# A change to a kernel

A Trainium2 kernel in Tile for eight cores. Each change is traced through the code before it is run; then its result is given, and at the end why.

## The inputs

From the reference program:

~~~python
D_MODEL = 1024
BATCH = 1
SEQ = 256
DEPTH = 4
N_MIXERS = 3
D_FF = 2816
CONV_WIDTH = 3
POOL_WINDOWS = (2, 4, 8, 16)
POOL_GROUPS = len(POOL_WINDOWS)
POOL_CH = D_MODEL // POOL_GROUPS
HEAD_DIM = 64
N_HEADS = D_MODEL // HEAD_DIM
N_KV_HEADS = 2
GQA_GROUP = N_HEADS // N_KV_HEADS
WINDOW = 128
BLOCK = 128
NUM_BUCKETS = 32
MAX_EXACT = NUM_BUCKETS // 2
MAX_DISTANCE = 128
EPS = 1e-6
N_A = (DEPTH + 2) // 3
N_B = (DEPTH + 1) // 3
N_C = DEPTH // 3
kernel_name = "interleaved_hybrid_conv_pool_swa_macaron"
_drawn_inputs = setup_float32
def setup_float32(seed: int = 0) -> dict:
    key = jax.random.key(0)
    ks = iter(jax.random.split(key, 32))
    def nrm(shape, scale):
        return jax.random.normal(next(ks), shape, jnp.float32) * scale
    def gain(shape):
        return 1.0 + nrm(shape, 0.1)
    qkv_w = (N_HEADS + 2 * N_KV_HEADS) * HEAD_DIM
    return {
        "x": nrm((BATCH, SEQ, D_MODEL), 1.0),
        "ffn1_norm": gain((DEPTH, D_MODEL)),
        "ffn1_w_in": nrm((DEPTH, D_MODEL, 2 * D_FF), D_MODEL ** -0.5),
        "ffn1_w_out": nrm((DEPTH, D_FF, D_MODEL), D_FF ** -0.5),
        "mix_norm": gain((DEPTH, D_MODEL)),
        "ffn2_norm": gain((DEPTH, D_MODEL)),
        "ffn2_w_in": nrm((DEPTH, D_MODEL, 2 * D_FF), D_MODEL ** -0.5),
        "ffn2_w_out": nrm((DEPTH, D_FF, D_MODEL), D_FF ** -0.5),
        "conv_w_in": nrm((N_A, D_MODEL, 3 * D_MODEL), D_MODEL ** -0.5),
        "conv_w": nrm((N_A, CONV_WIDTH, D_MODEL), CONV_WIDTH ** -0.5),
        "conv_w_out": nrm((N_A, D_MODEL, D_MODEL), D_MODEL ** -0.5),
        "pool_w": nrm((N_B, POOL_GROUPS, POOL_CH, POOL_CH), POOL_CH ** -0.5),
        "pool_b": nrm((N_B, D_MODEL), 0.02),
        "pool_scale": 0.5 + nrm((N_B, D_MODEL), 0.05),
        "attn_w_qkv": nrm((N_C, D_MODEL, qkv_w), D_MODEL ** -0.5),
        "attn_b_qkv": nrm((N_C, qkv_w), 0.02),
        "attn_q_norm": gain((N_C, HEAD_DIM)),
        "attn_k_norm": gain((N_C, HEAD_DIM)),
        "attn_sinks": nrm((N_C, N_HEADS), 0.5),
        "attn_w_o": nrm((N_C, N_HEADS * HEAD_DIM, D_MODEL), (N_HEADS * HEAD_DIM) ** -0.5),
        "attn_b_o": nrm((N_C, D_MODEL), 0.02),
        "rel_bias": nrm((NUM_BUCKETS, N_HEADS), 0.5),
    }
def setup_float32(seed=0):
    import zlib
    import numpy as np
    out = dict(_drawn_inputs(seed))
    spreads = {}
    factors = {'pool_b': 5.934,
     'attn_b_qkv': 3.533,
     'attn_q_norm': 3.162,
     'attn_k_norm': 3.825,
     'attn_sinks': 25.051,
     'attn_b_o': 3.751}
    for name, (base, spread) in spreads.items():
        noise = np.random.default_rng([zlib.crc32(name.encode()), seed]).standard_normal(out[name].shape)
        drawn = base * np.exp(spread * noise) if base else spread * noise
        out[name] = __import__('jax').numpy.asarray(drawn.astype(out[name].dtype))
    for name, factor in factors.items():
        out[name] = (out[name] * factor).astype(out[name].dtype)
    return out
def setup_inputs():
    return {k: jnp.asarray(v).astype(jnp.bfloat16) for k, v in setup_float32(0).items()}
~~~

## The kernel

This version passes the check below. Parts that the changes do not touch are left out, as marked.

~~~python
import math
import numpy as np
from concourse import bass, mybir
BF = mybir.dt.bfloat16
F32 = mybir.dt.float32
AF = mybir.ActivationFunctionType
ALU = mybir.AluOpType
CORES = ("core_a", "core_b", "hbm")
NT = 128
FS = 352
EPS = 1e-6
NWB = 5
SDT = F32
WINS = (2, 4, 8, 16)
def input_shard_spec():
    return {
        "x": (None, None, CORES),
        "ffn1_norm": (None, CORES),
        "mix_norm": (None, CORES),
        "ffn2_norm": (None, CORES),
        "ffn1_w_out": (None, CORES, None),
        "ffn2_w_out": (None, CORES, None),
        "conv_w": (None, None, CORES),
# ... lines 24 to 37 left out
def _tables():
    ident = np.eye(128, dtype=np.float32)
    t = np.arange(128)
    bands = np.zeros((4, 128, 3, 128), np.float32)
    for g, w in enumerate(WINS):
        src, dst = t[:, None], t[None, :]
        own = ((src <= dst) & (src > dst - w)).astype(np.float32)
        prev = (src - 128 > dst - w).astype(np.float32)
        cnt = np.minimum(t + 1, w).astype(np.float32)[None, :]
        bands[g, :, 0] = own / cnt - ident
        bands[g, :, 1] = own / w - ident
        bands[g, :, 2] = prev / w
    d = np.arange(384) - 127
    ok = (d >= 0) & (d < 128)
    onehot = np.zeros((32, 384), np.float32)
    b = _buckets(np.clip(d, 0, 127))
# ... lines 54 to 59 stand in the diff
    G = [list(range(8))]
    ident_np, bands_np, onehot_np, mask_np = _tables()
    ident_d = nc.inline_tensor(ident_np, name="t_ident")
# ... lines 63 to 69 stand in the diff
        wpool = st.enter_context(tc.sbuf_pool(name="wts", bufs=1))
        xpool = st.enter_context(tc.sbuf_pool(name="xch", bufs=1))
        apool = st.enter_context(tc.sbuf_pool(name="act", bufs=2))
# ... lines 73 to 91 stand in the diff
        nc.vector.memset(negh[:], -0.5)
        ones8 = cpool.tile([8, 1], F32, name="ones8")
        nc.vector.memset(ones8[:], 1.0 / 1024.0)
# ... lines 95 to 122 stand in the diff
            wo = wpool.tile([128, 8, 128], BF, name=f"cwo{j}")
            for b in (1, 2, 0):
                for k in range(0, 8, 2):
                    nc.sync.dma_start(
                        out=wi[:, b, k:k + 2],
                        in_=ins["conv_w_in"][j, k * 128:(k + 2) * 128, bass.ds(pid * 128 + b * 1024, 128)].rearrange("(k p) c -> p k c", p=128))
            for k in range(0, 8, 2):
                nc.sync.dma_start(out=wo[:, k:k + 2], in_=ins["conv_w_out"][j, k * 128:(k + 2) * 128].rearrange("(k p) c -> p k c", p=128))
            conv_w[j] = (wi, wo)
        P, A = {}, {}
        def raw(name, shape, src, eng=None):
            b = cpool.tile(shape, BF, name=name + "_b")
            (eng or nc.sync).dma_start(out=b[:], in_=src)
# ... lines 136 to 144 stand in the diff
            A["sink_b"] = raw("sink", [128, 2], ins["attn_sinks"][:, :].to_broadcast([128, 2]))
            A["rb_b"] = raw("rb", [32, 2], ins["rel_bias"][:, :])
            gq_b = cpool.tile([128, 2], BF, name="gq_b")
            for h in range(2):
                nc.sync.dma_start(out=gq_b[h * 64:h * 64 + 64, 0:1], in_=ins["attn_q_norm"].rearrange("o p -> p o"))
                nc.sync.dma_start(out=gq_b[h * 64:h * 64 + 64, 1:2], in_=ins["attn_k_norm"].rearrange("o p -> p o"))
            A["gq_b"] = gq_b
            bqkv = ins["attn_b_qkv"]
            ba_b = cpool.tile([128, 256], BF, name="ba_b")
            nc.sync.dma_start(out=ba_b[:, 0:128], in_=bqkv[:, bass.ds(pid * 128, 128)].to_broadcast([128, 128]))
            nc.sync.dma_start(out=ba_b[:, 128:192], in_=bqkv[:, bass.ds(kof + 1024, 64)].to_broadcast([128, 64]))
            nc.sync.dma_start(out=ba_b[:, 192:256], in_=bqkv[:, bass.ds(kof + 1152, 64)].to_broadcast([128, 64]))
            A["ba_b"] = ba_b
            oh_f = cpool.tile([32, 384], F32, name="oh_f")
            nc.sync.dma_start(out=oh_f[:], in_=onehot_d[:, :])
            mk = cpool.tile([2, 384], F32, name="mk")
            nc.sync.dma_start(out=mk[:], in_=mask_d[:, :])
            A["oh_f"], A["mk"] = oh_f, mk
            band = cpool.tile([128, 3, 128], F32, name="band")
            nc.sync.dma_start(out=band[:], in_=bands_d[bass.ds(pid // 2, 1)].rearrange("o p k c -> p (o k) c"))
            A["band"] = band
        def load_pool():
            P["w"] = wpool.tile([128, 2, 128], BF, name="plw")
            nc.sync.dma_start(out=P["w"][:], in_=ins["pool_w"][0, 0].rearrange("(k p) c -> p k c", p=128))
        def load_attn():
            wqkv = ins["attn_w_qkv"]
            kof = pid // 4 * 64
            wa = wpool.tile([128, 8, 256], BF, name="awqkv")
            wo = wpool.tile([128, 8, 128], BF, name="awo")
            for k in range(0, 8, 2):
                ks = slice(k * 128, k * 128 + 256)
                nc.sync.dma_start(out=wa[:, k:k + 2, 0:128], in_=wqkv[0, ks, bass.ds(pid * 128, 128)].rearrange("(k p) c -> p k c", p=128))
                nc.sync.dma_start(out=wa[:, k:k + 2, 128:192], in_=wqkv[0, ks, bass.ds(kof + 1024, 64)].rearrange("(k p) c -> p k c", p=128))
                nc.sync.dma_start(out=wa[:, k:k + 2, 192:256], in_=wqkv[0, ks, bass.ds(kof + 1152, 64)].rearrange("(k p) c -> p k c", p=128))
            for k in range(0, 8, 2):
                nc.sync.dma_start(out=wo[:, k:k + 2], in_=ins["attn_w_o"][0, k * 128:k * 128 + 256].rearrange("(k p) c -> p k c", p=128))
            A.update(wa=wa, wo=wo)
            A["kT"] = cpool.tile([128, 2, 128], SDT, name="kT")
            A["v"] = cpool.tile([128, 2, 64], BF, name="vtok")
        def f32copy(name, b):
# ... lines 185 to 210 stand in the diff
            bias = cpool.tile([128, 2, 256], F32, name="bias")
            nc.vector.tensor_copy(bias[:], A["brev"][:, :, ::-1])
            A["bias"] = bias
        ev = [[xpool.tile([128, 8, NT], BF, name=f"ev{s}{b}") for b in range(2)] for s in range(2)]
        rv = [[xpool.tile([128, 8, NT], BF, name=f"rv{s}{b}") for b in range(2)] for s in range(2)]
        ssv = [[xpool.tile([8, NT], F32, name=f"ssv{s}{b}") for b in range(2)] for s in range(2)]
        fin = [xpool.tile([128, 8, NT], BF, name=f"fin{s}") for s in range(2)]
        shared = [t[:] for l in ev + rv + ssv for t in l] + [t[:] for t in fin]
        bufs = {"ev": ev, "rv": rv, "ss": ssv}
        cnt = {}
        def nxt(kind, s):
# ... lines 222 to 240 stand in the diff
        zbuf = {}
        pidv = nc.vector.partition_id()
        with tc.collective(replica_groups=G, shared_outs=shared, sems=80) as cc, \
                tc.manual_schedule(engines={mybir.EngineType.PE, mybir.EngineType.DVE, mybir.EngineType.Activation, mybir.EngineType.Pool}):
            semi = iter(cc.sems)
            def bcast(dst, src, **kw):
                sem = next(semi)
                inc = cc.remote_dma_broadcast_einops(dst, src, remote_sem=sem, **kw)
                cc.wait_inc(sem, inc, acquire=[dst])
            def pow_half(o, i):
                e = negh[:, :1] if o.shape[1] == 1 else negh[:, :1].to_broadcast([128, o.shape[1]])
                nc.gpsimd.tensor_tensor(o, i, e, ALU.pow)
            def gather(s, t):
# ... lines 254 to 282 stand in the diff
                nc.tensor.matmul(mp[:], sslot[s][:], ones8[:], start=True, stop=True)
                t = apool.tile([128, 1], F32, name="rm", tag="rm")
                nc.vector.tensor_copy(t[:], mp[:])
# ... lines 286 to 292 stand in the diff
                def up(c):
                    w = 128 if c < 2 else 96
                    gp = psum.tile([128, 2, 128], F32, name="gp", tag="gu", bufs=3)
                    for k in range(8):
                        nc.tensor.matmul(gp[:, :, :w], h[s][:, k, :], win[:, k, :, c * 128:c * 128 + w], start=k == 0, stop=k == 7)
                    gps.append(gp)
                def act(c):
                    w = 128 if c < 2 else 96
                    r, gp = rcol[s], gps[c]
                    sg = apool.tile([128, 128], F32, name="sg", tag="sg", bufs=4)
                    nc.scalar.activation(sg[:, :w], gp[:, 0, :w], AF.Silu, scale=r[:])
                    gg = apool.tile([128, 128], BF, name="g", tag="g", bufs=4)
                    nc.vector.scalar_tensor_tensor(gg[:, :w], gp[:, 1, :w], r[:], sg[:, :w], ALU.mult, ALU.mult)
                    gs.append(gg)
                def down(c):
# ... lines 308 to 341 stand in the diff
                    for k in range(8):
                        nc.tensor.matmul(zp[:], half[:], dst[:, k, :], start=False, stop=k == 7)
                    xo = apool.tile([128, NT], BF, name="xo", tag="yb")
# ... lines 345 to 359 stand in the diff
                    nc.tensor.matmul(zp[:], w[:, k, :], h[s][:, k, :], start=k == 0, stop=k == 7)
                return zp
            def conv(s, j, g, gn):
                wi, wo = conv_w[j]
                cw = A["cw"]
                if s == 0:
                    zb = cpool.tile([128, 2 + 2 * NT], F32, name=f"zb{j}")
                    nc.vector.memset(zb[:, 0:2], 0.0)
                    zbuf[j] = zb
                zb = zbuf[j]
                cp = psum.tile([128, 3, NT], F32, name="cp", tag="gu", bufs=3)
                def mm(b):
                    for k in range(8):
# ... lines 373 to 407 stand in the diff
                up = psum.tile([128, NT], F32, name="utp", tag="gu", bufs=3)
# ... lines 409 to 418 stand in the diff
                    nc.tensor.matmul(zp[:], u[:], band[:, 0, :], start=True, stop=True)
# ... lines 420 to 432 stand in the diff
                qk = psum.tile([128, 256], F32, name="qk", tag="gu", bufs=3)
# ... lines 434 to 499 stand in the diff
                        nc.tensor.matmul(op[hh * 64:hh * 64 + 64, :], A["v"][:, kb, :], pts[:, hh * nk + kb, :], start=kb == 0, stop=kb == nk - 1)
# ... lines 501 to 515 stand in the diff
                tp = psum.tile([128, NT], BF, name="xt", tag="tr", bufs=1)
                nc.tensor.transpose(tp[:], xin[s][:], ident[:])
                xs = apool.tile([128, NT], BF, name="xs", tag="xs", bufs=4)
                nc.vector.tensor_scalar(xs[:], tp[:], gcol(0, 0), None, ALU.mult)
                gather(s, xs[:])
                xn = apool.tile([128, NT], F32, name="xn", tag=f"xn{s}", bufs=2)
                nc.vector.tensor_copy(xn[:], tp[:])
# ... lines 523 to 545 stand in the diff
                        yield from conv(s, i // 3, gcol(i, 2), gn)
                    elif i == 1:
                        hooks((i, "pool", s))
                        yield from poolmix(s, gcol(i, 2), gn)
# ... lines 550 to 567 stand in the diff
~~~

## The check

Each version is built for the chip and then run in the instruction-level simulator with its race detector on. The run must end, and the outputs must be finite and agree with the reference within bounds. A version can fail by a data race, a semaphore race, a deadlock, NaN or inf, wrong values, a read of memory that it has not written, or a refusal by the build. The simulator fills memory that was never written with NaN and refuses most reads of bytes that still belong to an earlier tile. Tile gives a tile its slot at its first write; tiles of one tag take their slots in the order in which the code first writes them, while other ready work may be reordered; a deadlock over slots is found when the kernel is built.

## Change 1, to the kernel above

~~~diff
--- before.py
+++ after.py
@@ -54,6 +54,58 @@
     onehot[b[ok], np.arange(384)[ok]] = 1.0
     maskrow = np.where(ok, 0.0, -1e30).astype(np.float32)
     return ident, bands, onehot, np.stack([maskrow, maskrow])
+GATH = {2: 2.0, 1: 0.2}
+SEG = {
+    "start": [(0.2, {})],
+    "ffn": [(1.05, GATH), (1.05, {}), (0.8, {}), (0.07, {2: 0.7}), (0.6, {1: 0.35, 3: 1.0}), (0.6, {3: 0.9}), (0.52, {}),
+            (0.5, {1: 2.3}), (0.07, {1: 1.0})],
+    "ffn_last": [(1.05, GATH), (1.05, {}), (0.8, {}), (0.07, {2: 0.7}), (0.6, {1: 0.35, 3: 1.0}), (0.6, {3: 0.9}), (0.52, {}),
+                 (0.5, {1: 2.3})],
+    "conv": [(1.05, GATH), (0.55, {}), (0.22, {1: 0.8}), (0.53, {1: 4.0}), (0.07, {1: 1.0})],
+    "pool": [(0.25, {2: 2.4, 1: 1.3}), (0.4, {1: 1.4}), (0.07, {1: 1.0})],
+    "attn": [(1.1, GATH), (0.44, {1: 3.4}), (0.85, {1: 0.75}), (0.2, {1: 3.6}), (0.2, {1: 0.55}), (0.53, {1: 2.0}),
+             (0.07, {1: 1.0})],
+}
+STAGES = ["start", "ffn", "conv", "ffn", "ffn", "pool", "ffn", "ffn", "attn", "ffn", "ffn", "conv", "ffn_last"]
+def _merge_order():
+    segs = [g for st in STAGES for g in SEG[st]]
+    n = len(segs)
+    def ready(i, ends):
+        r = 0.0
+        for k, lat in segs[i][1].items():
+            if k <= i:
+                r = max(r, ends[-k] + lat)
+        return r
+    layer = {(0, 0): [(0.0, 0.0, (0.0,) * 3, (0.0,) * 3, None)]}
+    for _ in range(2 * n):
+        new = {}
+        for (a, b), states in layer.items():
+            for stt in states:
+                _, t, ea, eb, path = stt
+                for h in range(2):
+                    i = (a, b)[h]
+                    if i >= n or (h == 1 and b + 2 > a and a < n):
+                        continue
+                    e = (ea, eb)[h]
+                    end = max(t, ready(i, e)) + segs[i][0]
+                    e = e[1:] + (end,)
+                    na, nb = (e, eb) if h == 0 else (ea, e)
+                    key = (a + 1 - h, b + h)
+                    sc = end
+                    for q, ee in ((key[0], na), (key[1], nb)):
+                        if q < n:
+                            sc += 0.4 * max(0.0, ready(q, ee) - end)
+                    new.setdefault(key, []).append((sc, end, na, nb, (path, h)))
+        layer = {}
+        for key, v in new.items():
+            v.sort(key=lambda z: z[0])
+            layer[key] = v[:12]
+    _, t, _, _, path = min(layer[n, n], key=lambda z: z[1])
+    order = []
+    while path:
+        path, h = path
+        order.append(h)
+    return order[::-1], n
 def kernel(tc, ins, outs):
     nc = tc.nc
     out = outs[0]
@@ -63,7 +115,6 @@
     bands_d = nc.inline_tensor(bands_np, name="t_bands")
     onehot_d = nc.inline_tensor(onehot_np, name="t_onehot")
     mask_d = nc.inline_tensor(mask_np, name="t_mask")
-    pid = nc.sync.partition_id()
     from contextlib import ExitStack
     with ExitStack() as st:
         cpool = st.enter_context(tc.sbuf_pool(name="const", bufs=1))
@@ -73,19 +124,19 @@
         psum = st.enter_context(tc.psum_pool(name="ps", bufs=1))
         dpool = st.enter_context(tc.tile_pool(name="dr", bufs=1, space=bass.MemoryType.DRAM))
         xin = [cpool.tile([128, 128], BF, name=f"xin{s}") for s in range(2)]
-        for s in range(2):
-            nc.scalar.dma_start(out=xin[s][:], in_=ins["x"][0, s * 128:(s + 1) * 128, :])
+        nc.sync.dma_start(out=xin[0][:], in_=ins["x"][0, 0:128, :])
         ident_f = cpool.tile([128, 128], F32, name="ident_f")
         nc.sync.dma_start(out=ident_f[:], in_=ident_d[:, :])
+        gains = cpool.tile([128, 3, 4], BF, name="gains")
+        norms = ("ffn1_norm", "mix_norm", "ffn2_norm")
+        nc.sync.dma_start(out=gains[:, 0, :], in_=ins[norms[0]].rearrange("l p -> p l"))
+        nc.sync.dma_start(out=xin[1][:], in_=ins["x"][0, 128:256, :])
         ident = cpool.tile([128, 128], BF, name="ident")
         nc.vector.tensor_copy(ident[:], ident_f[:])
         half = cpool.tile([128, 128], BF, name="half")
         nc.vector.tensor_scalar(half[:], ident_f[:], 0.5, None, ALU.mult)
-        gains = cpool.tile([128, 3, 4], BF, name="gains")
-        for j, nm in enumerate(("ffn1_norm", "mix_norm", "ffn2_norm")):
-            nc.sync.dma_start(out=gains[:, j, :], in_=ins[nm].rearrange("l p -> p l"))
         gain = cpool.tile([128, 3, 4], F32, name="gain")
-        nc.vector.tensor_copy(gain[:], gains[:])
+        nc.vector.tensor_copy(gain[:, 0], gains[:, 0])
         ones_c = cpool.tile([128, 1], BF, name="ones_c")
         nc.vector.memset(ones_c[:], 1.0)
         negh = cpool.tile([128, 1], F32, name="negh")
@@ -95,28 +146,32 @@
         ones_f = cpool.tile([128, 128], F32, name="ones_f")
         nc.vector.memset(ones_f[:], 1.0)
         ffn_w = {}
-        def load_ffn(i, j):
-            nm = "ffn1" if j == 0 else "ffn2"
-            n = len(ffn_w)
-            if n < NWB:
-                win = wpool.tile([128, 8, 2, FS], BF, name=f"win{n}")
-                wout = wpool.tile([128, 3, 1024], BF, name=f"wout{n}")
-            else:
-                win, wout = list(ffn_w.values())[n - NWB]
-            src = ins[f"{nm}_w_in"]
-            kc = 2 if n == 0 else 1
+        def load_win(i, j, win, kc):
+            src = ins["ffn1_w_in" if j == 0 else "ffn2_w_in"]
             for k in range(0, 8, kc):
                 for gu in range(2):
                     nc.sync.dma_start(
                         out=win[:, k:k + kc, gu, :],
                         in_=src[i, k * 128:(k + kc) * 128, bass.ds(pid * FS + gu * 2816, FS)]
                         .rearrange("(k p) c -> p k c", p=128))
-            so = ins[f"{nm}_w_out"]
+        def load_wout(i, j, wout, cuts):
+            so = ins["ffn1_w_out" if j == 0 else "ffn2_w_out"]
             for c in range(3):
                 kk = 128 if c < 2 else 96
-                for lo, hi in ((0, 352), (352, 704), (704, 1024)):
+                for lo, hi in zip(cuts[:-1], cuts[1:]):
                     nc.sync.dma_start(out=wout[:kk, c, lo:hi], in_=so[i, c * 128:c * 128 + kk, lo:hi])
-            ffn_w[i, j] = (win, wout)
+        def ffn_bufs(i, j):
+            n = len(ffn_w)
+            if n < NWB:
+                w = (wpool.tile([128, 8, 2, FS], BF, name=f"win{n}"), wpool.tile([128, 3, 1024], BF, name=f"wout{n}"))
+            else:
+                w = list(ffn_w.values())[n - NWB]
+            ffn_w[i, j] = w
+            return w
+        def load_ffn(i, j):
+            win, wout = ffn_bufs(i, j)
+            load_win(i, j, win, 1)
+            load_wout(i, j, wout, (0, 352, 704, 1024))
         conv_w = {}
         def load_conv(j):
             wi = wpool.tile([128, 3, 8, 128], BF, name=f"cwi{j}")
@@ -136,9 +191,6 @@
             return b
         def load_small():
             kof = pid // 4 * 64
-            A["cw_b"] = cpool.tile([128, 2, 3], BF, name="cw_b")
-            for j in range(2):
-                nc.sync.dma_start(out=A["cw_b"][:, j], in_=ins["conv_w"][j].rearrange("w p -> p w"))
             A["pb_b"] = raw("pb", [128, 1], ins["pool_b"].rearrange("o p -> p o"))
             A["ps_b"] = raw("psc", [128, 1], ins["pool_scale"].rearrange("o p -> p o"))
             A["bo_b"] = raw("abo", [128, 1], ins["attn_b_o"].rearrange("o p -> p o"))
@@ -185,26 +237,50 @@
             f = cpool.tile(list(b.shape), F32, name=name)
             nc.vector.tensor_copy(f[:], b[:])
             return f
+        def load_cw():
+            A["cw_b"] = cpool.tile([128, 2, 3], BF, name="cw_b")
+            for j in range(2):
+                nc.sync.dma_start(out=A["cw_b"][:, j], in_=ins["conv_w"][j].rearrange("w p -> p w"))
+            for j in (1, 2):
+                nc.sync.dma_start(out=gains[:, j, :], in_=ins[norms[j]].rearrange("l p -> p l"))
+        def prep0():
+            A["cw"] = f32copy("cw", A["cw_b"])
         def prep1():
-            A["cw"] = f32copy("cw", A["cw_b"])
             P["b"], P["s"] = f32copy("pbf", A["pb_b"]), f32copy("psf", A["ps_b"])
+            P["sb"] = cpool.tile([128, 1], F32, name="psb")
+            nc.vector.tensor_tensor(P["sb"][:], P["b"][:], P["s"][:], ALU.mult)
+            P["sg"] = cpool.tile([128, 1], F32, name="psg")
+            nc.vector.tensor_tensor(P["sg"][:], P["s"][:], gain[:, 2, 1:2], ALU.mult)
+            P["sbg"] = cpool.tile([128, 1], F32, name="psbg")
+            nc.vector.tensor_tensor(P["sbg"][:], P["sb"][:], gain[:, 2, 1:2], ALU.mult)
             A["bo"] = f32copy("abof", A["bo_b"])
+            A["bog"] = cpool.tile([128, 1], F32, name="abog")
+            nc.vector.tensor_tensor(A["bog"][:], A["bo"][:], gain[:, 2, 2:3], ALU.mult)
             A["ba"] = f32copy("baf", A["ba_b"])
-            A["sink"] = f32copy("sinkf", A["sink_b"])
+            nsink = cpool.tile([128, 2], F32, name="nsink")
+            nc.vector.tensor_scalar(nsink[:], A["sink_b"][:], -1.0, None, ALU.mult)
+            A["nsink"] = nsink
+            A["sb"] = []
+            for q in range(2):
+                sb = cpool.tile([128, 2, 128 * (q + 1) + 1], F32, name=f"sb{q}")
+                nc.vector.tensor_copy(sb[:, :, 128 * (q + 1):], nsink[:].unsqueeze(2))
+                A["sb"].append(sb)
             gq_f = f32copy("gq_f", A["gq_b"])
             gqk = cpool.tile([128, 1], F32, name="gqk")
-            nc.vector.scalar_tensor_tensor(gqk[:], gq_f[:, 0:1], 0.125, gq_f[:, 1:2], ALU.mult, ALU.mult)
+            nc.vector.scalar_tensor_tensor(gqk[:], gq_f[:, 0:1], -0.125, gq_f[:, 1:2], ALU.mult, ALU.mult)
             A["gqk"] = gqk
             oh = cpool.tile([32, 384], BF, name="oh")
             nc.vector.tensor_copy(oh[:], A["oh_f"][:])
             tp = psum.tile([2, 384], F32, name="tpt", tag="sm", bufs=2)
             nc.tensor.matmul(tp[:], A["rb_b"][:], oh[:], start=True, stop=True)
             tb = cpool.tile([2, 384], F32, name="tb")
-            nc.vector.tensor_tensor(tb[:], tp[:], A["mk"][:], ALU.add)
+            nc.vector.scalar_tensor_tensor(tb[:], tp[:], -1.0, A["mk"][:], ALU.mult, ALU.subtract)
             td = dpool.tile([2, 384], F32, name="td")
             nc.sync.dma_start(out=td[:], in_=tb[:])
+            A["td"] = td
+        def load_bias():
             brev = cpool.tile([128, 2, 256], F32, name="brev")
-            tda = td[:]
+            tda = A["td"][:]
             nc.sync.dma_start(out=brev[:], in_=bass.AP(tda.tensor, tda.offset, [[1, 128], [384, 2], [1, 256]]))
             A["brev"] = brev
         def prep2():
@@ -222,19 +298,20 @@
             c = cnt.get((kind, s), 0)
             cnt[kind, s] = c + 1
             return bufs[kind][s][c % 2]
-        load_ffn(0, 0)
-        load_small()
+        w00 = ffn_bufs(0, 0)
+        load_wout(0, 0, w00[1], (0, 512, 1024))
+        pid = nc.sync.partition_id()
+        load_win(0, 0, w00[0], 2)
+        load_cw()
         load_conv(0)
         load_ffn(0, 1)
+        load_small()
         load_ffn(1, 0)
         load_pool()
-        load_ffn(1, 1)
-        load_attn()
-        load_ffn(2, 0)
-        load_conv(1)
         x = [None, None]
         xg = [None, None]
         h = [None, None]
+        xb = [None, None]
         sslot = [None, None]
         rcol = [None, None]
         uT = [None, None]
@@ -254,29 +331,39 @@
                 dst = nxt("ev", s)
                 bcast(dst[:], t, repeat="R p f -> S p R f")
                 h[s] = dst
-            def newx(s, z, g):
+            def newx(s, z, g, zscale=None):
                 if g is not None:
                     xs = apool.tile([128, NT], BF, name="xs", tag="xs", bufs=4)
                     nc.vector.scalar_tensor_tensor(xs[:], z, g, xg[s][:], ALU.mult, ALU.add)
                     gather(s, xs[:])
                 xn = apool.tile([128, NT], F32, name="xn", tag=f"xn{s}", bufs=2)
-                nc.vector.tensor_tensor(xn[:], z, x[s][:], ALU.add)
+                if zscale is None:
+                    nc.vector.tensor_tensor(xn[:], z, x[s][:], ALU.add)
+                else:
+                    nc.vector.scalar_tensor_tensor(xn[:], z, zscale, x[s][:], ALU.mult, ALU.add)
                 x[s] = xn
+            def add_bias(s, b):
+                t = apool.tile([128, NT], F32, name="xb", tag=f"xb{s}", bufs=1)
+                nc.scalar.activation(t[:], x[s][:], AF.Identity, bias=b)
+                x[s] = t
             def square(s):
                 sq = apool.tile([128, NT], BF, name="sq", tag="sq", bufs=2)
                 nc.scalar.activation(sq[:], x[s][:], AF.Square)
                 return sq
-            def send_ss(s, sq, gn):
+            def send_ss(s, sq, gn, gb=None):
                 sp = psum.tile([1, NT], F32, name="sp", tag="sm", bufs=2)
                 nc.tensor.matmul(sp[:], ones_c[:], sq[:], start=True, stop=True)
                 sr = apool.tile([1, NT], F32, name="sr", tag="sr", bufs=4)
-                nc.vector.tensor_scalar(sr[:], sp[:], EPS * 128.0, None, ALU.add)
+                nc.scalar.activation(sr[:], sp[:], AF.Copy, bias=EPS * 128.0)
                 d2 = nxt("ss", s)
                 bcast(d2[:], sr[:], repeat="R p f -> S (R p) f")
                 sslot[s] = d2
                 if gn is not None:
                     g = apool.tile([128, NT], F32, name="xg", tag=f"xg{s}", bufs=2)
-                    nc.scalar.activation(g[:], x[s][:], AF.Copy, scale=gn)
+                    if gb is None:
+                        nc.scalar.activation(g[:], x[s][:], AF.Copy, scale=gn)
+                    else:
+                        nc.scalar.activation(g[:], x[s][:], AF.Identity, scale=gn, bias=gb[:])
                     xg[s] = g
             def get_rcol(s):
                 mp = psum.tile([128, 1], F32, name="mp", tag="sm", bufs=2)
@@ -286,7 +373,7 @@
                 r = apool.tile([128, 1], F32, name="rcol", tag="rcol", bufs=4)
                 pow_half(r[:], t[:])
                 rcol[s] = r
-            def ffn(s, i, j, g, gn, last=False):
+            def ffn(s, i, j, g, gn, gb=None, last=False):
                 win, wout = ffn_w[i, j]
                 gt = apool.tile([128, 3, NT], BF, name="gt", tag="gt")
                 gps, gs = [], []
@@ -308,34 +395,56 @@
                     kk = 128 if c < 2 else 96
                     for q in range(2):
                         nc.tensor.matmul(yp[q][:], gt[:kk, c, :], wout[:kk, c, q * 512:(q + 1) * 512], start=c == 0, stop=c == 2)
-                up(0)
-                yield 1.05, 0.0
-                get_rcol(s)
-                up(1)
-                act(0)
-                yield 1.05, 0.0
-                up(2)
-                act(1)
-                yield 0.8, 0.6
-                tp = psum.tile([128, 2, NT], BF, name="tp", tag="tr", bufs=1)
-                for c in range(2):
-                    nc.tensor.transpose(tp[:, c], gs[c][:], ident[:])
-                nc.vector.tensor_copy(gt[:, 0:2, :], tp[:])
-                act(2)
-                yield 0.15, 0.5
+                if (s, i, j) == (0, 0, 0):
+                    for c in range(3):
+                        gps.append(psum.tile([128, 2, 128], F32, name="gp", tag="gu", bufs=3))
+                    for k in range(8):
+                        for c in range(3):
+                            w = 128 if c < 2 else 96
+                            nc.tensor.matmul(gps[c][:, :, :w], h[s][:, k, :], win[:, k, :, c * 128:c * 128 + w], start=k == 0, stop=k == 7)
+                        if k == 3:
+                            get_rcol(s)
+                    yield
+                    act(0)
+                    yield
+                    act(1)
+                    act(2)
+                    yield
+                else:
+                    up(0)
+                    yield
+                    get_rcol(s)
+                    up(1)
+                    act(0)
+                    yield
+                    up(2)
+                    act(1)
+                    act(2)
+                    yield
+                def tr(c, eng):
+                    w = 128 if c < 2 else 96
+                    tp = psum.tile([128, NT], BF, name="tp", tag="tr", bufs=1)
+                    nc.tensor.transpose(tp[:w, :], gs[c][:, :w], ident[:])
+                    if eng == "a":
+                        nc.scalar.activation(gt[:w, c, :], tp[:w, :], AF.Copy)
+                    else:
+                        nc.vector.tensor_copy(gt[:w, c, :], tp[:w, :])
+                tr(0, "a")
+                yield
                 yp = [psum.tile([128, 512], F32, name=f"yp{q}", tag=f"y{q}", bufs=1) for q in range(2)]
+                tr(1, "v")
                 down(0)
-                tp = psum.tile([128, 2, NT], BF, name="tp", tag="tr", bufs=1)
-                nc.tensor.transpose(tp[:96, 0], gs[2][:, :96], ident[:])
-                nc.scalar.activation(gt[:96, 2, :], tp[:96, 0], AF.Copy)
+                yield
+                tr(2, "a")
                 down(1)
+                yield
                 down(2)
                 ys = apool.tile([128, 8, NT], BF, name="ys", tag="ys")
                 nc.vector.tensor_copy(ys[:, 0:4], yp[0][:].rearrange("p (a b) -> p a b", a=4))
                 nc.scalar.activation(ys[:, 4:8], yp[1][:].rearrange("p (a b) -> p a b", a=4), AF.Copy)
                 dst = nxt("rv", s)
                 bcast(dst[:], ys[:], rearrange="R p S f -> S p R f")
-                yield 1.65, 2.3
+                yield
                 zp = psum.tile([128, NT], F32, name="zp", tag="sm", bufs=2)
                 if last:
                     nc.tensor.matmul(zp[:], x[s][:], ident_f[:], start=True, stop=False)
@@ -345,15 +454,15 @@
                     nc.vector.tensor_copy(xo[:], zp[:])
                     bcast(fin[s][:], xo[:], repeat="R p f -> S p R f")
                     nc.sync.dma_start(out=out[0, s * 128:(s + 1) * 128, :], in_=fin[s][:].rearrange("p r f -> p (r f)"))
-                    yield 0.5, 0.0
+                    yield
                     return
                 for k in range(8):
                     nc.tensor.matmul(zp[:], dst[:, k, :], half[:], start=k == 0, stop=k == 7)
                 newx(s, zp[:], g)
                 sq = square(s)
-                yield 0.5, 1.1
-                send_ss(s, sq, gn)
-                yield 0.1, 0.9
+                yield
+                send_ss(s, sq, gn, gb)
+                yield
             def proj(s, w):
                 zp = psum.tile([128, NT], F32, name="zp", tag="sm", bufs=2)
                 for k in range(8):
@@ -373,35 +482,41 @@
                         nc.tensor.matmul(cp[:, b, :], wi[:, b, k, :], h[s][:, k, :], start=k == 0, stop=k == 7)
                 mm(1)
                 mm(2)
+                vs = apool.tile([128, NT], F32, name="vs", tag="vs")
+                nc.scalar.activation(vs[:], cp[:, 2], AF.Copy)
+                zr = apool.tile([128, NT], F32, name="zr", tag="zr")
+                nc.vector.tensor_tensor(zr[:], cp[:, 1], vs[:], ALU.mult)
+                yield
                 get_rcol(s)
                 dg = apool.tile([128, NT], F32, name="dg", tag="dg")
                 nc.vector.tensor_scalar(dg[:], ident_f[:], rcol[s][:], None, ALU.mult)
-                yield 1.05, 1.0
                 mm(0)
+                yield
                 rp = psum.tile([128, NT], F32, name="rp", tag="sm", bufs=2)
                 nc.tensor.matmul(rp[:], ones_f[:], dg[:], start=True, stop=True)
+                rb2 = apool.tile([128, NT], F32, name="rb2", tag="rb2")
+                nc.scalar.activation(rb2[:], rp[:], AF.Square)
                 rb = apool.tile([128, NT], F32, name="rbc", tag="rbc")
                 nc.scalar.activation(rb[:], rp[:], AF.Copy)
-                yield 0.9, 0.3
-                cv = apool.tile([128, 3, NT], F32, name="cv", tag="cv")
-                nc.vector.tensor_tensor(cv[:], cp[:], rb[:].unsqueeze(1).to_broadcast([128, 3, NT]), ALU.mult)
                 o = 2 + s * NT
-                nc.vector.tensor_tensor(zb[:, o:o + NT], cv[:, 1], cv[:, 2], ALU.mult)
+                nc.vector.tensor_tensor(zb[:, o:o + NT], zr[:], rb2[:], ALU.mult)
                 t0 = apool.tile([128, NT], F32, name="t0", tag="t0")
                 nc.vector.tensor_scalar(t0[:], zb[:, o:o + NT], cw[:, j, 2:3], None, ALU.mult)
                 t1 = apool.tile([128, NT], F32, name="t1", tag="t1")
                 nc.vector.scalar_tensor_tensor(t1[:], zb[:, o - 1:o - 1 + NT], cw[:, j, 1:2], t0[:], ALU.mult, ALU.add)
+                bw = apool.tile([128, NT], F32, name="bw", tag="bw")
+                nc.vector.tensor_tensor(bw[:], cp[:, 0], rb[:], ALU.mult)
                 t2 = apool.tile([128, NT], F32, name="t2", tag="t2")
                 nc.vector.scalar_tensor_tensor(t2[:], zb[:, o - 2:o - 2 + NT], cw[:, j, 0:1], t1[:], ALU.mult, ALU.add)
                 yb = apool.tile([128, NT], BF, name="yb", tag="yb")
-                nc.vector.tensor_tensor(yb[:], t2[:], cv[:, 0], ALU.mult)
+                nc.vector.tensor_tensor(yb[:], t2[:], bw[:], ALU.mult)
                 gather(s, yb[:])
-                yield 0.0, 3.4
+                yield
                 newx(s, proj(s, wo)[:], g)
                 sq = square(s)
-                yield 0.5, 1.1
+                yield
                 send_ss(s, sq, gn)
-                yield 0.1, 0.9
+                yield
             def poolmix(s, g, gn):
                 hn = apool.tile([128, 2, NT], BF, name="hn", tag="hn")
                 nc.vector.tensor_copy(hn[:], h[s][:, bass.ds(pidv // 2 * 2, 2), :])
@@ -409,10 +524,11 @@
                 for k in range(2):
                     nc.tensor.matmul(up[:], hn[:, k, :], P["w"][:, k, :], start=k == 0, stop=k == 1)
                 get_rcol(s)
+                add_bias(s, P["sb"][:])
                 u = cpool.tile([128, NT], F32, name=f"uT{s}")
                 nc.vector.tensor_scalar(u[:], up[:], rcol[s][:], None, ALU.mult)
                 uT[s] = u
-                yield 0.3, 1.2
+                yield
                 zp = psum.tile([128, NT], F32, name="zp", tag="sm", bufs=2)
                 band = A["band"]
                 if s == 0:
@@ -420,13 +536,11 @@
                 else:
                     nc.tensor.matmul(zp[:], u[:], band[:, 1, :], start=True, stop=False)
                     nc.tensor.matmul(zp[:], uT[0][:], band[:, 2, :], start=False, stop=True)
-                t0 = apool.tile([128, NT], F32, name="t0", tag="t0")
-                nc.vector.tensor_scalar(t0[:], zp[:], P["b"][:], P["s"][:], ALU.add, ALU.mult)
-                newx(s, t0[:], g)
+                newx(s, zp[:], P["sg"][:], P["s"][:])
                 sq = square(s)
-                yield 0.5, 1.1
+                yield
                 send_ss(s, sq, gn)
-                yield 0.1, 0.9
+                yield
             def attn(s, g, gn):
                 nk = s + 1
                 nw = nk * 128
@@ -434,66 +548,55 @@
                 for k in range(8):
                     nc.tensor.matmul(qk[:], h[s][:, k, :], A["wa"][:, k, :], start=k == 0, stop=k == 7)
                 get_rcol(s)
+                add_bias(s, A["bo"][:])
                 t = apool.tile([128, 4, 64], F32, name="qkv", tag="qkv")
                 tf = t[:].rearrange("p a b -> p (a b)")
                 nc.vector.scalar_tensor_tensor(tf, qk[:], rcol[s][:], A["ba"][:], ALU.mult, ALU.add)
                 nc.scalar.activation(A["v"][:, s, :], t[:, 3, :], AF.Copy)
                 sq = apool.tile([128, 3, 64], F32, name="qsq", tag="qsq")
-                nc.vector.tensor_tensor(sq[:], t[:, 0:3], t[:, 0:3], ALU.mult)
-                ms = apool.tile([128, 3], F32, name="ms", tag="ms")
-                nc.vector.tensor_reduce(ms[:], sq[:], mybir.AxisListType.X, ALU.add)
                 me = apool.tile([128, 3], F32, name="me", tag="me")
-                nc.vector.tensor_scalar(me[:], ms[:], 1.0 / 64.0, EPS, ALU.mult, ALU.add)
+                for c in range(3):
+                    nc.vector.tensor_tensor_reduce(sq[:, c], t[:, c], t[:, c], 1.0 / 64.0, EPS, ALU.mult, ALU.add, me[:, c:c + 1])
                 rs = apool.tile([128, 3], F32, name="rs", tag="rs")
                 pow_half(rs[:], me[:])
-                yield 1.05, 2.8
                 qn = apool.tile([128, 4, 64], F32, name="qn", tag="qn")
-                nc.vector.tensor_tensor(qn[:, 0:3], t[:, 0:3], rs[:].unsqueeze(2).to_broadcast([128, 3, 64]), ALU.mult)
-                nc.vector.tensor_copy(qn[:, 3], qn[:, 2])
+                nc.scalar.activation(qn[:, 2:4], t[:, 2:3].to_broadcast([128, 2, 64]), AF.Copy, scale=rs[:, 2:3])
+                nc.vector.tensor_tensor(qn[:, 0:2], t[:, 0:2], rs[:, 0:2].unsqueeze(2).to_broadcast([128, 2, 64]), ALU.mult)
+                yield
                 qT = apool.tile([128, NT], SDT, name="qT", tag="qT")
                 for c in range(2):
                     qp = psum.tile([128, NT], F32, name="qp", tag="sm", bufs=2)
-                    nc.tensor.transpose(qp[:], qn[:, 2 * c:2 * c + 2].rearrange("p a b -> p (a b)"), ident_f[:])
-                    if c == 0:
+                    nc.tensor.transpose(qp[:], qn[:, 2 - 2 * c:4 - 2 * c].rearrange("p a b -> p (a b)"), ident_f[:])
+                    if c == 1:
                         nc.scalar.activation(qT[:], qp[:], AF.Copy)
                     else:
                         nc.vector.tensor_scalar(A["kT"][:, s, :], qp[:], A["gqk"][:], None, ALU.mult)
+                yield
                 sc = [psum.tile([128, 256], F32, name=f"sc{hh}", tag=f"y{hh}", bufs=1) for hh in range(2)]
                 for hh in range(2):
                     ps_ = slice(hh * 64, hh * 64 + 64)
                     nc.tensor.matmul(sc[hh][:, :nw], qT[ps_, :], A["kT"][ps_, 0:nk, :], start=True, stop=True)
-                yield 0.9, 0.7
-                sb = apool.tile([128, 2, 256], F32, name="sb", tag="sb")
-                for hh in range(2):
-                    nc.vector.tensor_tensor(sb[:, hh, :nw], sc[hh][:, :nw], A["bias"][:, hh, 256 - nw:], ALU.add)
-                m = apool.tile([128, 2], F32, name="m", tag="m")
-                nc.vector.tensor_reduce(m[:], sb[:, :, :nw], mybir.AxisListType.X, ALU.max)
-                m2 = apool.tile([128, 2], F32, name="m2", tag="m2")
-                nc.vector.tensor_tensor(m2[:], m[:], A["sink"][:], ALU.max)
+                sb = A["sb"][s]
                 nm = apool.tile([128, 2], F32, name="nm", tag="nm")
-                nc.vector.tensor_scalar(nm[:], m2[:], -1.0, None, ALU.mult)
-                ds_ = apool.tile([128, 2], F32, name="ds", tag="ds")
-                nc.vector.tensor_tensor(ds_[:], A["sink"][:], nm[:], ALU.add)
                 den = apool.tile([128, 2], F32, name="den", tag="den")
-                pe = apool.tile([128, 2, 256], F32, name="pe", tag="pe")
-                for hh in range(2):
-                    nc.scalar.activation(pe[:, hh, :nw], sb[:, hh, :nw], AF.Exp, bias=nm[:, hh:hh + 1], accum_out=den[:, hh:hh + 1])
-                es = apool.tile([128, 2], F32, name="es", tag="es")
-                nc.scalar.activation(es[:], ds_[:], AF.Exp)
-                den2 = apool.tile([128, 2], F32, name="den2", tag="den2")
-                nc.vector.tensor_tensor(den2[:], den[:], es[:], ALU.add)
+                pe = apool.tile([128, 2, 257], F32, name="pe", tag="pe")
                 ri = apool.tile([128, 2], F32, name="ri", tag="ri")
-                nc.vector.reciprocal(ri[:], den2[:])
                 pn = apool.tile([128, 2, 256], BF, name="pn", tag="pn")
                 for hh in range(2):
+                    nc.vector.tensor_tensor_reduce(sb[:, hh, :nw], sc[hh][:, :nw], A["bias"][:, hh, 256 - nw:], 1.0, A["nsink"][:, hh:hh + 1], ALU.add, ALU.min, nm[:, hh:hh + 1])
+                for hh in range(2):
+                    nc.scalar.activation(pe[:, hh, :nw + 1], sb[:, hh, :], AF.Exp, scale=-1.0, bias=nm[:, hh:hh + 1], accum_out=den[:, hh:hh + 1])
+                nc.vector.reciprocal(ri[:], den[:])
+                for hh in range(2):
                     nc.vector.tensor_scalar(pn[:, hh, :nw], pe[:, hh, :nw], ri[:, hh:hh + 1], None, ALU.mult)
-                yield 0.0, 2.5
+                yield
                 pt = psum.tile([128, 4, 128], BF, name="pt", tag="gu", bufs=3)
                 for hh in range(2):
                     for kb in range(nk):
                         nc.tensor.transpose(pt[:, hh * nk + kb, :], pn[:, hh, kb * 128:(kb + 1) * 128], ident[:])
                 pts = apool.tile([128, 4, 128], BF, name="pts", tag="pts")
                 nc.vector.tensor_copy(pts[:, :2 * nk], pt[:, :2 * nk])
+                yield
                 op = psum.tile([128, NT], F32, name="op", tag="sm", bufs=2)
                 for hh in range(2):
                     for kb in range(nk):
@@ -501,15 +604,13 @@
                 ob = apool.tile([128, NT], BF, name="ob", tag="yb")
                 nc.vector.tensor_copy(ob[:], op[:])
                 gather(s, ob[:])
-                yield 0.6, 2.0
+                yield
                 zp = proj(s, A["wo"])
-                t0 = apool.tile([128, NT], F32, name="t0", tag="t0")
-                nc.vector.tensor_scalar(t0[:], zp[:], A["bo"][:], None, ALU.add)
-                newx(s, t0[:], g)
+                newx(s, zp[:], g)
                 sq = square(s)
-                yield 0.5, 1.1
+                yield
                 send_ss(s, sq, gn)
-                yield 0.1, 0.9
+                yield
             def gcol(i, j):
                 return gain[:, j, i:i + 1]
             def start(s):
@@ -523,23 +624,32 @@
                 x[s] = xn
                 sq = square(s)
                 send_ss(s, sq, gcol(0, 1))
-                yield 0.2, 2.0
+                yield
             def hooks(key):
-                if key == (0, "conv", 0):
+                if key == (0, 0, 1):
+                    for j in (1, 2):
+                        nc.vector.tensor_copy(gain[:, j], gains[:, j])
+                elif key == (0, "conv", 0):
+                    prep0()
+                elif key == (0, 1, 0):
                     prep1()
-                elif key == (0, "conv", 1):
+                    load_ffn(1, 1)
+                    load_bias()
+                    load_attn()
+                    load_ffn(2, 0)
+                    load_conv(1)
                     load_ffn(2, 1)
                 elif key == (1, 0, 0):
+                    prep2()
+                elif key == (1, 0, 1):
                     load_ffn(3, 0)
-                elif key == (1, "pool", 0):
-                    prep2()
                 elif key == (1, 1, 0):
                     load_ffn(3, 1)
             def program(s):
                 yield from start(s)
                 for i in range(4):
                     hooks((i, 0, s))
-                    yield from ffn(s, i, 0, gcol(i, 1), gcol(i, 2))
+                    yield from ffn(s, i, 0, gcol(i, 1), gcol(i, 2), {1: P.get("sbg"), 2: A.get("bog")}.get(i))
                     gn = gcol(i + 1, 0) if i < 3 else None
                     if i in (0, 3):
                         hooks((i, "conv", s))
@@ -550,18 +660,10 @@
                     else:
                         yield from attn(s, gcol(i, 2), gn)
                     hooks((i, 1, s))
-                    yield from ffn(s, i, 1, gn, gcol(i + 1, 1) if i < 3 else None, last=i == 3)
+                    yield from ffn(s, i, 1, gn, gcol(i + 1, 1) if i < 3 else None, None, i == 3)
             progs = [program(0), program(1)]
-            live, ready, seen, now = [True, True], [0.0, 0.7], [0, 0], 0.0
-            while any(live):
-                cand = [q for q in range(2) if live[q]]
-                if len(cand) == 2 and seen[1] + 1 >= seen[0]:
-                    cand = [0]
-                q = min(cand, key=lambda c: (max(ready[c], now), ready[c]))
-                try:
-                    dur, lat = next(progs[q])
-                    now = max(now, ready[q]) + dur
-                    ready[q] = now + lat
-                    seen[q] += 1
-                except StopIteration:
-                    live[q] = False
+            order, n = _merge_order()
+            for q in order:
+                next(progs[q])
+            for p in progs:
+                assert next(p, "end") == "end"
~~~

### Trace

1. Hunks in the diff's order.
   - `SEG`, `STAGES` and `_merge_order()` are new. They give a fixed list of stream numbers.
   - `pid` moves below `load_wout`.
   - The head loads `xin[0]`, `ident_f`, `gains[:, 0]` and `xin[1]`. The copy into `gain` narrows to `gain[:, 0]`.
   - `load_ffn` is split into `ffn_bufs`, `load_win` and `load_wout`. `load_cw` and `prep0` are new and `load_cw` fetches `gains[:, 1]` and `gains[:, 2]`. `prep1` builds `psb`, `psg`, `psbg`, `abog`, `nsink` and `sb0/sb1`. `load_bias` is split off.
   - Several loads move into `hooks`.
   - `newx`, `add_bias` and `send_ss` change. `ffn` has a special first trip and a `tr` helper on tag `tr`.
   - `conv`, `poolmix` and `attn` are recast.
   - `hooks` has new keys, and the driver becomes `for q in order: next(progs[q])`.

2. The merge order. A stream-1 step is skipped when `h == 1 and b + 2 > a and a < n`. At (0,0) this gives 2 > 0, so stream 0 goes first. At (1,0), 2 > 1, so stream 0 goes again. The first stream-1 step needs a = 2. Order therefore begins 0, 0. Segment counts: `start` has one yield and one entry; `ffn` has nine entries. In `ffn` the yields are three in the up/act part, then after `tr(0, "a")`, after `down(0)`, after `down(1)`, after the broadcast, after `square` and after `send_ss`, nine in all. The last `ffn` ends at the eighth. `conv` yields 5, `poolmix` 3, `attn` 7, matching `SEG`. The asserts at the end close.

3. `pid` is used in `load_win`, `load_conv`, `load_small` and `load_attn`, all called after `pid = nc.sync.partition_id()`. `load_wout` uses none. The name is bound in time.

4. PSUM. Tag `gu` has 3 banks, `sm` 2, `tr` 1, `y0` and `y1` one each: 8 banks. The first trip writes three `gp` tiles at once. Does another `gu` tile enter before they are freed? Stream 1 reaches its first `up(0)` only at b = 1, which needs a = 3, by which time `act(0)` of stream 0 is issued. Slot 0 is therefore released without waiting on stream 1. The three groups interleaved over k lie in separate banks, each up to 1024 bytes, so `start` in one does not clear another, as the Trainium skill's PSUM page has the zero region confined to the output's bank.

5. Weight buffers. `load_ffn(2, 1)` has n = 5 and takes entry 0, the weights of (0,0). It is issued at key (0,1,0), after 15 stream-0 segments (1 + 9 + 5). Stream 1 last reads `wout` of (0,0) in its eighth segment. A lag of eight segments would be needed for harm; the beam penalises idle time and nothing printed suggests such a lag. `load_ffn(3, 0)` takes (0,1)'s buffers when stream 1 has already left that stage. No failure is established here.

6. Who writes `gain` before each read? Writers printed:
   - `nc.vector.tensor_copy(gain[:, 0], gains[:, 0])`, in the head;
   - `for j in (1, 2): nc.vector.tensor_copy(gain[:, j], gains[:, j])`, under `if key == (0, 0, 1)`.
   The tile is [128, 3, 4] with norms in dim 1 and layers in dim 2. The head writes 4 of the 12 columns. The removed lines copied all 12.

7. Readers. `gcol(i, j)` returns `gain[:, j, i:i + 1]`. In `start`, `gcol(0, 0)` is `gain[:, 0, 0:1]`, which is written. Then comes `send_ss(s, sq, gcol(0, 1))`, that is `gain[:, 1, 0:1]`. Within `send_ss`, `gn is not None` holds and `gb` is None, so `nc.scalar.activation(g[:], x[s][:], AF.Copy, scale=gn)` reads those bytes on ScalarE.

8. Could the hook come first? `program(0)` runs `yield from start(s)`, whose only yield follows `send_ss`. This is the very first `next`. Key (0, 0, 1) is `hooks((i, 0, s))` with i = 0, s = 1, and so runs only when stream 1 is resumed after its own `start`, at b = 1. By step 2 stream 0 has run three segments by then. Stream 1's `start` also reads `gain[:, 1, 0:1]` before its own hook. Both reads precede the only write in traced order.

9. Could dependency tracking place the copy ahead? Dependencies follow the order in which accesses are written, so the read has no earlier producer, and the later DVE copy is a write after the read. The engines are also under `tc.manual_schedule`. `load_cw` fills `gains`, a different tile, which does not help. `cpool` has bufs=1 and the name `gain` its own slot, so the bytes of columns 4 to 11 were written by nobody. Those bytes hold the simulator's NaN fill.

10. Consequence. `xg[0]` = x times an unwritten scale. `newx` then forms `z * g + xg`, gathered to every core as the input of the first mixer, and all later layers depend on it.

11. Other places, briefly. `prep1` at (0,1,0) reads `gain[:, 2, 1:2]` after key (0,0,1), which is written. `P.get("sbg")` is evaluated at i = 1, after `prep1`. `prep2` at (1,0,0) follows `load_bias`. In `attn`, `sb[:, :, 128 * (s + 1)]` is filled by the `nsink` copy, and with scale -1 and bias `nm` the exponent is sink minus max, so the algebra holds. `qn[:, 2:4]` is K, sent through c = 0 into `kT`, in agreement.

12. Forecast. The gap of steps 6 to 9 is certain on every schedule and sits in the first segment of stream 0. It is a read of bytes never written, met before any NaN can travel to an output; NaN is the same fault's later form. No earlier refusal by the build is shown by the printed lines. The version is expected to fail by the unwritten read of `gain[:, 1, 0:1]`.

Verdict before the run: it reads memory that it has not written, or goes out of bounds (chance of passing: 4 in 100).

### Result

The version read memory that it had not written, or went out of bounds.

~~~text
concourse.bass_interp.WorkerFailure: Worker process crashed during simulation: 1 (exit code 1), 2 (exit code 1), 3 (exit code 1), 4 (exit code 1), 5 (exit code 1), 6 (exit code 1), 7 (exit code 1), 8 (exit code 1)
Worker 1 raised RuntimeError: Attempt to read data for sbuf tensor gain_123 (id: 12) accessed memory that's uninitialized
(The other workers' errors are in this exception's `raised`, and on stderr.)
~~~

## Trying a fix

Steps 6 to 9 already found this fault. Worker 1's `gain_123` is the tile `gain`, whose head copy fills only norm row 0 while `start` reads `gain[:, 1, 0:1]`. Row 1 is needed in the head. Row 2's hook also depends on stream 1's turn; key (0, 0, 0) removes that dependence.

~~~diff
--- before.py
+++ after.py
@@ -130,5 +130,6 @@
         gains = cpool.tile([128, 3, 4], BF, name="gains")
         norms = ("ffn1_norm", "mix_norm", "ffn2_norm")
-        nc.sync.dma_start(out=gains[:, 0, :], in_=ins[norms[0]].rearrange("l p -> p l"))
+        for j in range(2):
+            nc.sync.dma_start(out=gains[:, j, :], in_=ins[norms[j]].rearrange("l p -> p l"))
         nc.sync.dma_start(out=xin[1][:], in_=ins["x"][0, 128:256, :])
         ident = cpool.tile([128, 128], BF, name="ident")
@@ -137,5 +138,5 @@
         nc.vector.tensor_scalar(half[:], ident_f[:], 0.5, None, ALU.mult)
         gain = cpool.tile([128, 3, 4], F32, name="gain")
-        nc.vector.tensor_copy(gain[:, 0], gains[:, 0])
+        nc.vector.tensor_copy(gain[:, 0:2], gains[:, 0:2])
         ones_c = cpool.tile([128, 1], BF, name="ones_c")
         nc.vector.memset(ones_c[:], 1.0)
@@ -242,6 +243,5 @@
             for j in range(2):
                 nc.sync.dma_start(out=A["cw_b"][:, j], in_=ins["conv_w"][j].rearrange("w p -> p w"))
-            for j in (1, 2):
-                nc.sync.dma_start(out=gains[:, j, :], in_=ins[norms[j]].rearrange("l p -> p l"))
+            nc.sync.dma_start(out=gains[:, 2, :], in_=ins[norms[2]].rearrange("l p -> p l"))
         def prep0():
             A["cw"] = f32copy("cw", A["cw_b"])
@@ -627,7 +627,6 @@
                 yield
             def hooks(key):
-                if key == (0, 0, 1):
-                    for j in (1, 2):
-                        nc.vector.tensor_copy(gain[:, j], gains[:, j])
+                if key == (0, 0, 0):
+                    nc.vector.tensor_copy(gain[:, 2], gains[:, 2])
                 elif key == (0, "conv", 0):
                     prep0()
~~~

Rows 0 and 1 are now written before `start`, and row 2 is written before the `send_ss` of the first `ffn` in either stream. No tile or semaphore is added. `yp` on the single-buffered tags `y0` and `y1` is live across yields, so a merge order that puts the other stream's `down(0)` between them would deadlock at the build; change 1, with the same merge order, was built and reached the simulation. Chance of passing: 72 in 100.

The patched version passed the check.

The run confirms that the build, the race detector and the values accept the patched order; it was not run on a chip. The patch cures the fault. It gives up part of the deferral: the `mix_norm` load now stands ahead of `xin[1]`, and the row 2 copy stands on VectorE before stream 0's first `ffn`. The key change was not tested alone, and the `yp` deadlock did not appear at the build.

## Why change 1 failed

The deciding rule is the check's own: most reads of bytes that no instruction has written are refused, that of an activation's `scale` operand among them. Before the change, one copy of the whole `gain` tile in the head stood ahead of both streams, so no reader's place in the merge order mattered. By the code a chip would be harmed too, since `xg` would be scaled by whatever bytes lay there; not run.

The trace in hindsight. Steps 6 to 8 decided it and hold. Step 8's three segments are the minimum that the guard `b + 2 > a` allows at b = 1, not a fixed count. Step 5 stopped at a beam path that it did not compute, so its view of the lag was a guess; the patched version keeps those weight loads and the merge order, which is fixed before the build, and its values passed, so no harm from such a lag showed. Step 11 left unchecked the reader of norm 2 in stream 0's first `ffn`, `send_ss(s, sq, gn, gb)` with `gcol(0, 2)`. Its claim that `prep1` comes after key (0, 0, 1) rests on the same path, since the guard holds back stream 1 and not stream 0. The patched version makes that copy in stream 0 itself.

To carry over. When a copy that filled a whole constant tile is split and part of it moved into a hook keyed to one of two interleaved streams, check each slice's first reader in both streams, the start segments included, against the new writer's place.
